# A change to a kernel

A Trainium2 kernel in raw Bass. Each change is traced through the code before it is run; then its result is given, and at the end why.

## The inputs

From the reference program:

~~~python
D_MODEL = 1024
BATCH = 1
SEQ = 512
DEPTH = 2
DEC_BATCH = 8
DEC_SEQ = 8
PAST_LEN = 1024
PAGE_SIZE = 128
HEAD_DIM = 64
MIX_WIDTH = D_MODEL
H_A = (MIX_WIDTH // 2) // HEAD_DIM
D_A = H_A * HEAD_DIM
D_B = MIX_WIDTH - D_A
G_B = 8
DG_B = D_B // G_B
H_C = (MIX_WIDTH // 2) // HEAD_DIM
D_C = H_C * HEAD_DIM
D_D = MIX_WIDTH - D_C
CHUNK = 128
QBLOCK = 128
CONV_W = 3
D_FF = 4 * D_MODEL
N_EVEN = (DEPTH + 1) // 2
N_ODD = DEPTH // 2
EPS = 1e-6
FORGET_BIAS = 2.0
EVEN_WIDTHS = (D_A, D_A, D_A, H_A, D_B, D_B)
ODD_WIDTHS = (D_C, D_C, D_C, D_D, D_D, D_D)
kernel_name = "fox_sgu_stickbreak_shortconv_decoder_step"
~~~

The reference program's inputs, by name, type and shape:

~~~text
x_prompt: float32 [1, 512, 1024]
x_sample: float32 [8, 8, 1024]
cache_fox_k: float32 [1, 80, 128, 8, 64]
cache_fox_v: float32 [1, 80, 128, 8, 64]
cache_fox_logf: float32 [1, 80, 128, 8]
cache_sb_k: float32 [1, 80, 128, 8, 64]
cache_sb_v: float32 [1, 80, 128, 8, 64]
state_conv: float32 [1, 8, 2, 512]
page_table: int32 [8, 8]
g_mix: float32 [2, 1024]
g_mlp: float32 [2, 1024]
g_final: float32 [1024]
w_up: float32 [2, 1024, 4096]
w_down: float32 [2, 4096, 1024]
w_in_even: float32 [1, 1024, 2568]
b_forget: float32 [1, 8]
sgu_g: float32 [1, 512]
sgu_b: float32 [1, 512]
w_spatial: float32 [1, 8, 128, 128]
b_spatial: float32 [1, 8, 128]
w_out_even: float32 [1, 1024, 1024]
w_in_odd: float32 [1, 1024, 3072]
conv_w: float32 [1, 3, 512]
w_out_odd: float32 [1, 1024, 1024]
~~~

## The kernel

This version passes the check below. Parts that the changes do not touch are left out, as marked.

~~~python
import concourse.bass as bass
from concourse import mybir
from contextlib import ExitStack
def trunk(nc, x_prompt, x_sample, cache_fox_k, cache_fox_v, cache_fox_logf, cache_sb_k, cache_sb_v, state_conv,
          page_table, g_mix, g_mlp, g_final, w_up, w_down, w_in_even, b_forget, sgu_g, sgu_b, w_spatial,
          b_spatial, w_out_even, w_in_odd, conv_w, w_out_odd,
          y_prompt, y_sample, p_fox_k, p_fox_v, p_fox_logf, p_sb_k, p_sb_v, p_conv,
          s_fox_k, s_fox_v, s_fox_logf, s_sb_k, s_sb_v, s_conv, s_sgu_v):
    F32, F32R, I32 = mybir.dt.float32, mybir.dt.float32r, mybir.dt.int32
    ALU, ACT, AX = mybir.AluOpType, mybir.ActivationFunctionType, mybir.AxisListType
    ds = bass.ds
    P = 128
    NP = x_prompt.shape[1]
    NB, NT = x_sample.shape[0], x_sample.shape[1]
    NS = NB * NT
    T = NP + NS
    TH = T // 2
    DM = x_prompt.shape[2]
    KT = DM // P
    TT = NP // P
    NH, HD = cache_fox_k.shape[3], cache_fox_k.shape[4]
    DA = NH * HD
    CT = DA // P
    POOL = cache_fox_k.shape[1]
    PG = page_table.shape[1]
    FG = w_up.shape[2] // DM
    GB = w_spatial.shape[1]
    QS = float(HD) ** -0.5
    EPS = 1e-6
    NEG = -1e30
    HT = NH * NT
    NCV = conv_w.shape[1]
    G_IN0, G_OUT0 = 0, 5 * CT
    G_MLP0 = G_OUT0 + KT
    G_IN1 = G_MLP0 + 2 * FG * KT
# ... lines 36 to 39 left out
    with ctx:
# ... lines 41 to 51 left out
        HH = place("HH", [P, KT, T], F32R)
        HL = place("HL", [P, KT, T], F32R)
# ... lines 54 to 57 left out
        R = place("R", [P, T], F32)
        SQS = place("SQS", [P, T], F32)
        TMP = place("TMP", [P, 2, T], F32)
        ident = place("ident", [P, P], F32)
# ... lines 62 to 64 left out
        after = place("after", [P, P], F32)
        after_r = place("after_r", [P, P], F32R)
        before = place("before", [P, P], F32)
# ... lines 68 to 76 left out
        vec = place("vec", [P, n_vec], F32)
# ... lines 78 to 83 left out
        small = place("small", [P, 96], F32)
# ... lines 85 to 90 left out
        VN = place("VN", [P, TT + 1, DA], F32)
# ... lines 92 to 98 left out
        WSN = place("WSN", [P, GB, P], F32, vr_addr)
        WST = place("WST", [P, GB, P], F32, vr_addr + 4096)
        g_row = place("g_row", [P, DA], F32, vr_addr + 8192)
        b_row = place("b_row", [P, DA], F32, vr_addr + 10240)
        bs_row = place("bs_row", [P, CT, P], F32, vr_addr + 12288)
        WBD = place("WBD", [NS, GB, NB, NT], F32, vr_addr + 14336)
        scratch = at[0]
        PB = place("PB", [P, 3 * CT, T], F32)
        KN = place("KN", [P, TT + 1, DA], F32)
        after_kn = at[0]
        GN = place("GN", [P, TT + 1, DA], F32)
# ... lines 110 to 115 left out
        UE = place("UE", [P, CT, 2 + NP], F32)
        SE = place("SE", [P, CT, NB, 2 + NT], F32)
# ... lines 118 to 129 left out
        S_ = place("S_", [P, SC], F32)
# ... lines 131 to 133 left out
        MX = place("MX", [P, NP - P], F32, l_addr + 2048)
# ... lines 135 to 145 left out
        B = [ctx.enter_context(nc.psum_tensor(f"B{i}", [P, 512], F32)) for i in range(4)]
        B4 = ctx.enter_context(nc.psum_tensor("B4", [P, 512], F32))
# ... lines 148 to 150 left out
        B = B + [B4, B5, B6, B7]
# ... lines 152 to 156 left out
        S = {}
# ... lines 158 to 171 left out
        for L in range(2):
            sems(f"nat_turned{L}", f"nat_dve{L}", f"nat_act{L}", *[f"k_in{L}_{i}" for i in range(4)], f"v_in{L}",
                 f"k_turned{L}", f"kt_copied{L}", f"v_used{L}", f"prompt_av{L}",
                 f"dec_out{L}", f"q_block{L}")
        sems("os_high", "os_low", "qk_high", "qk_low", "v_high", "v_low", "o_high", "o_low", "scores", "shifted", "probs", "p_high", "p_low", "dec_shifted", "dec_probs", "dec_av", "av_copied", "av_turned", "prompt_out",
             "biased", "max_step", "max_turned", "max_rows", "max_diag", "max_spread", "dec_biased",
             "dec_max_part", "dec_max_turned", "dec_max_rows", "dec_max_diag", "dec_max_spread", "rden", "dec_rden",
             "sb_abs", "sb_exp", "sb_ln", "sb_ls", "sb_min", "dsb_min", "sb_sp", "sp_high", "sp_low", "cum", "dsb_abs", "dsb_exp", "dsb_ln",
# ... lines 180 to 197 stand in the diff
        out_v = [w_out_even[0].rearrange("(k p) n -> p k n", p=P), w_out_odd[0].rearrange("(k p) n -> p k n", p=P)]
        FCOL = 3 * DA
        cache_k = [cache_fox_k, cache_sb_k]
        cache_v = [cache_fox_v, cache_sb_v]
# ... lines 202 to 216 stand in the diff
        N_STORES = 5 + 4 + 2
        block = ctx.enter_context(nc.Block())
        @block.sync
        def _(sp):
            sp.dma_start(XN[:, 0:TT, :], x_prompt[0].rearrange("(i p) d -> p i d", p=P)).then_inc(S["x_in"], 16)
            sp.dma_start(XN[0:NS, TT, :], x_sample.rearrange("b t d -> (b t) d")).then_inc(S["x_in"], 16)
            sp.dma_start(pages[0:1, :], page_table.rearrange("(o a) b -> o (a b)", o=1)).then_inc(S["pt_in"], 16)
            sp.dma_start(vec_rows[0:2 * KT, :], g_mix.rearrange("l (k p) -> (l k) p", p=P)).then_inc(S["vec_in"], 16)
            sp.dma_start(vec_rows[2 * KT:4 * KT, :], g_mlp.rearrange("l (k p) -> (l k) p", p=P)).then_inc(S["vec_in"], 16)
            sp.dma_start(vec_rows[4 * KT:5 * KT, :], g_final.rearrange("(k p) -> k p", p=P)).then_inc(S["vec_in"], 16)
            sp.dma_start(vec_rows[5 * KT:n_vec, :], conv_w[0].rearrange("w (k p) -> (w k) p", p=P)).then_inc(S["vec_in"], 16)
            sp.dma_start(bf[:, :], b_forget[0:1, :].partition_broadcast(P)).then_inc(S["small_in"], 16)
            def load_weights(view, col0):
                def body(g, i, u, more):
                    sp.wait_ge(S["w_low"], g + 1)
# ... lines 232 to 254 stand in the diff
                    sp.dma_start(KR[:, j % 4, :], cache_k[L][0][ds(v, 1)].rearrange("o p h d -> (o p) (h d)")
                                 ).then_inc(S[f"k_in{L}_{j % 4}"], 16)
                def load_v(s, first_wait):
                    for j in range(PG):
                        v = sp.value_load(pages[0:1, ds(s * PG + j, 1)], min_val=0, max_val=POOL - 1)
                        if j == 0 and first_wait:
                            sp.wait_ge(S["sgu_out"], 4)
                        if j == 0:
                            sp.wait_ge(S[f"v_used{L}"], s + 1)
# ... lines 264 to 270 stand in the diff
                with sp.Fori(1, NB - 1) as s:
                    for j in range(4, PG):
# ... lines 273 to 288 left out
        def _(pool):
# ... lines 290 to 310 left out
            for t, cmp, rows, base, fill in ((seq_upto, ALU.is_ge, slice(0, NS), 0, 0.0), (seq_upto, ALU.is_ge, slice(NS, P), 0, 0.0),
# ... lines 312 to 314 left out
                step(sel(out=t[rows], in_=t[rows], compare_op=cmp, fill=fill, base=base, pattern=[[NT, NB], [1, NT]], channel_multiplier=-1))
# ... lines 316 to 319 left out
                pool.dma_start(lf_raw[q:q + 1, :, :], cache_fox_logf[0][ds(v, 1)]).then_inc(S["lfp_in"], 16)
            for L in range(2):
# ... lines 322 to 347 stand in the diff
        @block.scalar
        def _(act):
            A = nc.scalar.activation
            nc.scalar.preload_act_table_set("natural_log_exp_and_others")
            act.sem_inc(S["evac_act"], 2)
            def cut_high(g):
                act.wait_ge(S[f"w_loaded{g % 2}"], 16 * (g // 2 + 1))
                if g > 1:
# ... lines 356 to 362 stand in the diff
                A(WH[1 - u][:], WR[1 - u][:], ACT.Copy).then_inc(S["w_high"], 1)
            def loads_after(g, u):
                return (g - u) * 8 + (16 if u == 0 else 32)
            def evac_in(tile_of):
                def body(g, i, u, more):
                    next_high(g, u, more)
                    act.wait_ge(S["unit_done"], g + 2)
                    A(tile_of(i)[:, 0:TH], B[2 * u][:, 0:TH], ACT.Copy).then_inc(S["evac_act"], 1)
                return body
# ... lines 372 to 377 left out
                act.sem_inc(S["evac_act"], 1)
            def evac_up(L, grp):
                m0 = L * FG * KT + grp * KT
                def body(g, i, u, more):
                    next_high(g, u, more)
                    act.wait_ge(S["unit_done"], g + 2)
                    act.wait_ge(S["evac_dve"], g + 1)
                    for h in range(2):
                        last = A(TMP[:, u, h * TH:(h + 1) * TH], B[2 * u + h][:, 0:TH], ACT.Relu)
                    last.then_inc(S["evac_act"], 1)
                    act.wait_ge(S["relu_squared"], i + (m0 + 1))
                    A(ffH[grp % 2][:, ds(i, 1), :], TMP[:, u, :], ACT.Copy).then_inc(S["ff_high"], 1)
# ... lines 390 to 404 left out
            cut_high(0)
            cut_high(1)
            norm(0)
            act.wait_ge(S["wf_in"], 16)
            A(WFH[:], WF[:], ACT.Copy).then_inc(S["wf_high"], 1)
            for L in range(2):
# ... lines 411 to 446 stand in the diff
                act.wait_ge(S[f"nat_dve{L}"], n_nat_dve)
                act.wait_ge(S[f"q_block{L}"], 1)
                def stage_qk(it):
                    A(qH[:], PA[:, ds(it, 1), 0:NP].rearrange("p o t -> p (o t)"), ACT.Copy, scale=QS)
                    A(kH[:], PA[:, ds(it + CT, 1), 0:NP].rearrange("p o t -> p (o t)"), ACT.Copy).then_inc(S["qk_high"], 1)
# ... lines 452 to 547 left out
                for n, (kind, grp) in enumerate(MLP_ORDER):
                    last = L == 1 and n == len(MLP_ORDER) - 1
                    body = evac_up(L, grp) if kind == "up" else evac_sq if grp == FG - 1 else evac_none
# ... lines 551 to 554 left out
        def _(dve):
            V = nc.vector
            dve.sem_inc(S["evac_dve"], 2)
            dve.sem_inc(S["w_low"], 2)
            def cut_low(g, u):
# ... lines 560 to 566 stand in the diff
                    next_low(g, u, more)
                    dve.wait_ge(S["unit_done"], g + 2)
                    V.tensor_copy(tile_of(i)[:, TH:T], B[2 * u + 1][:, 0:TH]).then_inc(S["evac_dve"], 1)
                return body
            def evac_add(squares):
                def body(g, i, u, more):
                    next_low(g, u, more)
                    dve.wait_ge(S["unit_done"], g + 2)
                    for h in range(2):
                        x = X[:, ds(i, 1), h * TH:(h + 1) * TH].rearrange("p o t -> p (o t)")
                        last = V.tensor_tensor(x, B[2 * u + h][:, 0:TH], x, ALU.add)
                    last.then_inc(S["evac_dve"], 1)
                    if squares:
                        dve.wait_ge(S["evac_act"], g + 3)
                        V.tensor_tensor(SQS[:], SQS[:], TMP[:, u, :], ALU.add).then_inc(S["sum_step"], 1)
                return body
            def evac_up(L, grp):
                m0 = L * FG * KT + grp * KT
                def body(g, i, u, more):
                    next_low(g, u, more)
                    dve.wait_ge(S["evac_act"], g + 3)
                    V.tensor_tensor(TMP[:, u, :], TMP[:, u, :], TMP[:, u, :], ALU.mult).then_inc(S["relu_squared"], 1)
                    dve.wait_ge(S["ff_high"], i + (m0 + 1))
                    V.tensor_tensor(ffL[grp % 2][:, ds(i, 1), :], TMP[:, u, :].unsqueeze(1),
                                    ffH[grp % 2][:, ds(i, 1), :].bitcast(F32), ALU.subtract).then_inc(S["evac_dve"], 1)
# ... lines 592 to 627 left out
            cut_low(0, 0)
            cut_low(1, 1)
            norm(0)
            dve.wait_ge(S["wf_high"], 1)
            V.tensor_tensor(WFL[:], WF[:], WFH[:].bitcast(F32), ALU.subtract).then_inc(S["wf_low"], 1)
            for L in range(2):
# ... lines 634 to 640 stand in the diff
                    for j in range(PG - 2, -1, -1):
                        dve.wait_ge(S["lf_suffix_step"], PG - 1 - j)
                        V.tensor_tensor(lf_suf[:, :, :, j], lf_suf[:, :, :, j + 1], lf_pos[:, :, :, j + 1], ALU.add).then_inc(S["lf_suffix_step"], 1)
                    dve.wait_ge(S["lf_suffix_step"], PG)
                    V.memset(small[:, 95:96], 0.0).then_inc(S["lf_suffixed"], 1)
                    dve.wait_ge(S["f_turned"], 1)
                    dve.wait_ge(S["small_in"], 16)
                    V.tensor_tensor(LF[:, 0], B[6][:, 0:(TT + 1) * NH].rearrange("p (i h) -> p i h", h=NH),
                                    bf[:].unsqueeze(1).broadcast_to([P, TT + 1, NH]), ALU.add).then_inc(S["f_biased"], 1)
# ... lines 650 to 665 stand in the diff
                    dve.wait_ge(S["ws_turned"], 1)
                    for h in range(2):
# ... lines 668 to 727 stand in the diff
                        last = V.tensor_tensor(SE[:, c, :, 2:2 + NT], PB[:, CT + c, NP:T].rearrange("p (b t) -> p b t", t=NT),
                                               PB[:, 2 * CT + c, NP:T].rearrange("p (b t) -> p b t", t=NT), ALU.mult)
                    last.then_inc(S["ue_set"], 1)
                    dve.wait_ge(S["ue_set"], 1)
                    V.tensor_copy(tail[:, :, 0:2], UE[:, :, NP:NP + 2])
# ... lines 733 to 758 stand in the diff
                    dve.wait_ge(S["stored"], 16 * 5)
                else:
                    dve.wait_ge(S["stored"], 16 * 9)
# ... lines 762 to 872 left out
                def step(s, it, e, more):
# ... lines 874 to 907 left out
                    for f in range(2):
                        rf = slice(HD * f, HD * f + HD)
                        src = B4[rf, 2 * P:3 * P].rearrange("p (c r) -> p c r", c=CT)[:, :, f * NT:(f + 1) * NT]
# ... lines 911 to 933 left out
                for n, (kind, grp) in enumerate(MLP_ORDER):
                    last = L == 1 and n == len(MLP_ORDER) - 1
                    body = evac_up(L, grp) if kind == "up" else evac_add(grp == FG - 1)
# ... lines 937 to 942 left out
                V.tensor_copy(XN[0:NS, TT, k * P:(k + 1) * P], B[2 * (k % 2) + 1][0:NS, 0:P]).then_inc(S["y_copied"], 1)
        @block.tensor
        def _(pe):
            M = nc.tensor.matmul
            TR = nc.tensor.transpose
            pe.sem_inc(S["unit_done"], 1)
# ... lines 949 to 953 left out
            def unit(hi, lo, also=None):
                def body(g, i, u, more):
                    pe.wait_ge(S["w_low"], g + 3)
                    pe.wait_ge(S["evac_act"], g + 1)
                    pe.wait_ge(S["evac_dve"], g + 1)
                    for k in range(KT):
                        for n, (w, x) in enumerate(((WH, hi), (WH, lo), (WL, hi))):
                            for h in range(2):
                                last = M(B[2 * u + h][:, 0:TH], w[u][:, k, :], x[:, k, h * TH:(h + 1) * TH],
                                         start=(k == 0 and n == 0), stop=(k == KT - 1 and n == 2))
                    last.then_inc(S["unit_done"], 1)
                return body
# ... lines 966 to 989 left out
            for k in range(KT):
                if k >= 2:
                    pe.wait_ge(S["x_copied"], k - 1)
                for i in range(TT):
                    TR(B[2 * (k % 2)][:, i * P:(i + 1) * P], XN[:, i, k * P:(k + 1) * P], ident[:])
                TR(B[2 * (k % 2) + 1][:, 0:NS], XN[0:NS, TT, k * P:(k + 1) * P], ident[0:NS, 0:NS]).then_inc(S["x_turned"], 1)
            rms(0, "x_summed", KT)
            for L in range(2):
# ... lines 998 to 1004 stand in the diff
                        last = TR(B[7][:, h * NB * PG:(h + 1) * NB * PG], lf_raw[:, :, h], ident[0:NB * PG, 0:NB * PG])
                    last.then_inc(S["lf_turned"], 1)
                    pe.wait_ge(S["wf_low"], 1)
                    for k in range(KT):
                        for n, (w, x) in enumerate(((WFH, HH), (WFH, HL), (WFL, HH))):
# ... lines 1010 to 1013 left out
                    pe.wait_ge(S["lf_suffixed"], 1)
                    flat = lambda t: t[:].rearrange("p h b j -> p (h b j)")
                    M(B[7][:, :], after[:], flat(lf_pos), start=True, stop=False)
                    M(B[7][:, :], ones[:], flat(lf_suf), start=False, stop=True).then_inc(S["lf_tail"], 1)
                    pe.wait_ge(S["f_copied"], 1)
                    for i in range(TT + 1):
# ... lines 1020 to 1038 stand in the diff
                            M(B[5][:, i * NH:(i + 1) * NH], (upto if ii == i else ones)[:], LF[:, 3, ii, :], start=(ii == 0), stop=(ii == i))
# ... lines 1040 to 1070 stand in the diff
                else:
                    pe.wait_ge(S["conv_low"], CT)
# ... lines 1073 to 1075 left out
                QR = 32
# ... lines 1077 to 1107 left out
                def ahead(s):
                    if L == 0:
                        pe.wait_ge(S["max_step"], s * (TT - 1) + (TT - 1))
                        for i in range(TT):
                            src = S_[:, 0:P] if i == 0 else MX[:, (i - 1) * P:i * P]
# ... lines 1113 to 1123 left out
                def step(s, it, e, more):
# ... lines 1125 to 1166 left out
                    for c in range(CT):
                        o = c * QW
                        rows = slice(c * QR, (c + 1) * QR)
# ... lines 1170 to 1199 left out
                for n, (kind, grp) in enumerate(MLP_ORDER):
                    if kind == "up":
                        first = 2 if n == 0 else 0
# ... lines 1203 to 1238 left out
~~~

## The check

Each version is built for the chip and then run in the instruction-level simulator with its race detector on. The run must end, and the outputs must be finite and agree with the reference within bounds. A version can fail by a data race, a semaphore race, a deadlock, NaN or inf, wrong values, a read of memory that it has not written, or a refusal by the build. The simulator fills memory that was never written with NaN and refuses most reads of bytes that still belong to an earlier tile.

## Change 1, to the kernel above

~~~diff
--- before.py
+++ after.py
@@ -180,18 +180,18 @@
              "dsb_sp", "dsb_masked", "dec_suffix", "dec_cum")
         NORM_G = [0, 2 * KT, KT, 3 * KT, 4 * KT]
         CONV_V = 5 * KT
-        def unit_loop(eng, body, g0, n, last_plain=False, first_plain=False):
+        def unit_loop(eng, body, g0, n, last_plain=False, first_plain=False, i0=0):
             first = 2 if first_plain else 0
             for u in range(first):
-                body(g0 + u, u, u, u == 1)
+                body(g0 + u, i0 + u, u, "second" if u == 0 else None)
             turns = (n - first) // 2 - (1 if last_plain else 0)
             with eng.Fori(0, turns) as it:
                 for u in range(2):
-                    body(it * 2 + (g0 + first + u), it * 2 + (first + u), u, True)
+                    body(it * 2 + (g0 + first + u), it * 2 + (i0 + first + u), u, "next")
             if last_plain:
                 for u in range(2):
                     i = n - 2 + u
-                    body(g0 + i, i, u, u == 0)
+                    body(g0 + i, i0 + i, u, "next" if u == 0 else None)
         up_v = [w_up[l].rearrange("(k p) n -> p k n", p=P) for l in range(2)]
         dn_v = [w_down[l].rearrange("(g k p) n -> g p k n", p=P, k=KT) for l in range(2)]
         in_v = [w_in_even[0].rearrange("(k p) n -> p k n", p=P), w_in_odd[0].rearrange("(k p) n -> p k n", p=P)]
@@ -202,15 +202,22 @@
         MLP_ORDER = [("up", 0), ("up", 1), ("down", 0), ("up", 2), ("down", 1), ("up", 3), ("down", 2), ("down", 3)]
         G_IN, G_OUT, G_MLP = [G_IN0, G_IN1], [G_OUT0, G_OUT1], [G_MLP0, G_MLP1]
         n_b = [2 * CT, 3 * CT]
-        NAT = [[("k", i) for i in range(TT + 1)] + [("v", i) for i in range(TT + 1)] + [("g", i) for i in range(TT + 1)],
+        G_QKV = [G_IN[L] + n_b[L] for L in range(2)]
+        NG = TT + 1
+        NAT = [[("g", i) for i in range(TT + 1)] + [("k", i) for i in range(TT + 1)] + [("v", i) for i in range(TT + 1)],
                [("k", i) for i in range(TT + 1)] + [("v", i) for i in range(TT + 1)]]
         def pa_tile(i):
             return PA[:, ds(i, 1), :].rearrange("p o t -> p (o t)")
         def pb_tile(i):
             return PB[:, ds(i, 1), :].rearrange("p o t -> p (o t)")
+        def nat_counts(L, kind):
+            n = max(n for n, (k, i) in enumerate(NAT[L]) if k == kind) + 1
+            return (n + 1) // 2, n // 2
         def nat_src(kind, c, i):
             t = {"k": PA[:, CT + c, :], "v": PA[:, 2 * CT + c, :], "g": PB[:, CT + c, :]}[kind]
             return t[:, i * P:min((i + 1) * P, T)]
+        def nat_bank(L, n):
+            return B[4 + n % 2] if L == 0 and n < NG else B[n % 4]
         def nat_dst(kind, i):
             t = {"k": KN, "v": VN, "g": GN}[kind]
             return t[:, i, :] if i < TT else t[0:NS, i, :]
@@ -232,23 +239,13 @@
                     sp.dma_start(WR[u][:, :, :], view[:, :, ds(i * P + col0, P)]).then_inc(S[f"w_loaded{u}"], 16)
                 return body
             for L in range(2):
+                side = FCOL + (NH if L == 0 else 0)
+                for u in range(2):
+                    load_weights(in_v[L], side)(G_IN[L] + u, u, u, None)
                 if L == 0:
-                    for u in range(2):
-                        load_weights(in_v[L], 0)(G_IN[L] + u, u, u, True)
                     sp.dma_start(WF[:, :, :], in_v[0][:, :, FCOL:FCOL + P]).then_inc(S["wf_in"], 16)
-                    unit_loop(sp, load_weights(in_v[L], 2 * P), G_IN[L] + 2, 3 * CT - 2)
-                else:
-                    unit_loop(sp, load_weights(in_v[L], 0), G_IN[L], 3 * CT)
-                unit_loop(sp, load_weights(in_v[L], FCOL + (NH if L == 0 else 0)), G_IN[L] + 3 * CT, n_b[L])
-                if L == 0:
-                    sp.wait_ge(S["lf_suffixed"], 1)
-                    sp.wait_ge(S["d_past"], 1)
-                    sp.dma_start(WSN[:, :, :], w_spatial[0].rearrange("g t s -> t g s")).then_inc(S["sgu_in"], 16)
-                    sp.dma_start(g_row[:, :], sgu_g[0:1, :].partition_broadcast(P)).then_inc(S["sgu_in"], 16)
-                    sp.dma_start(b_row[:, :], sgu_b[0:1, :].partition_broadcast(P)).then_inc(S["sgu_in"], 16)
-                    for g in range(GB):
-                        sp.dma_start(bs_row[HD * (g % 2):HD * (g % 2) + HD, g // 2, :],
-                                     b_spatial[0, g:g + 1, :].partition_broadcast(HD)).then_inc(S["sgu_in"], 16)
+                unit_loop(sp, load_weights(in_v[L], side + 2 * P), G_IN[L] + 2, n_b[L] - 2)
+                unit_loop(sp, load_weights(in_v[L], 0), G_QKV[L], 3 * CT)
                 def load_k(s, j):
                     v = sp.value_load(pages[0:1, ds(s * PG + j, 1)], min_val=0, max_val=POOL - 1)
                     sp.wait_ge(S[f"k_turned{L}"], s * PG + (j + 1))
@@ -264,7 +261,7 @@
                         sp.dma_start(VR[:, j, :], cache_v[L][0][ds(v, 1)].rearrange("o p h d -> (o p) (h d)")
                                      ).then_inc(S[f"v_in{L}"], 16)
                 for u in range(2):
-                    load_weights(out_v[L], 0)(G_OUT[L] + u, u, u, True)
+                    load_weights(out_v[L], 0)(G_OUT[L] + u, u, u, None)
                 for j in range(PG + 4):
                     load_k(j // PG, j % PG)
                 load_v(0, L == 0)
@@ -322,26 +319,33 @@
                 tk_p, tk_s = ((p_fox_k, s_fox_k), (p_sb_k, s_sb_k))[L]
                 tv_p, tv_s = ((p_fox_v, s_fox_v), (p_sb_v, s_sb_v))[L]
                 if L == 0:
+                    pool.wait_ge(S["lf_suffixed"], 1)
+                    pool.wait_ge(S["d_past"], 1)
+                    pool.dma_start(WSN[:, :, :], w_spatial[0].rearrange("g t s -> t g s")).then_inc(S["sgu_in"], 16)
+                    pool.dma_start(g_row[:, :], sgu_g[0:1, :].partition_broadcast(P)).then_inc(S["sgu_in"], 16)
+                    pool.dma_start(b_row[:, :], sgu_b[0:1, :].partition_broadcast(P)).then_inc(S["sgu_in"], 16)
+                    for g8 in range(GB):
+                        pool.dma_start(bs_row[HD * (g8 % 2):HD * (g8 % 2) + HD, g8 // 2, :],
+                                       b_spatial[0, g8:g8 + 1, :].partition_broadcast(HD)).then_inc(S["sgu_in"], 16)
                     pool.wait_ge(S["f_logf"], 1)
                     pool.dma_start(p_fox_logf[0, 0].rearrange("(i p) h -> p i h", p=P), LF[:, 3, 0:TT, :]).then_inc(S["stored"], 16)
                     pool.dma_start(s_fox_logf[0].rearrange("b t h -> (b t) h"), LF[NS:P, 3, TT, :]).then_inc(S["stored"], 16)
-                pool.wait_ge(S[f"nat_dve{L}"], 3)
-                pool.wait_ge(S[f"nat_act{L}"], 2)
-                pool.dma_start(tk_p[0, 0].rearrange("(i p) h d -> p i (h d)", p=P), KN[:, 0:TT, :]).then_inc(S["stored_kn"], 16)
-                pool.dma_start(tk_s[0].rearrange("b t h d -> (b t) (h d)"), KN[0:NS, TT, :]).then_inc(S["stored_kn"], 16)
-                pool.wait_ge(S[f"nat_dve{L}"], 5)
-                pool.wait_ge(S[f"nat_act{L}"], 5)
-                pool.dma_start(tv_p[0, 0].rearrange("(i p) h d -> p i (h d)", p=P), VN[:, 0:TT, :]).then_inc(S["stored"], 16)
-                pool.dma_start(tv_s[0].rearrange("b t h d -> (b t) (h d)"), VN[0:NS, TT, :]).then_inc(S["stored"], 16)
-                if L == 0:
                     pool.wait_ge(S["ln_done"], 1)
                     pool.dma_start(s_sgu_v[0].rearrange("b t d -> (b t) d"), GN[0:NS, TT, :]).then_inc(S["stored"], 16)
-                if L == 1:
-                    pool.wait_ge(S["nat_act1"], 5)
+                else:
+                    pool.wait_ge(S["unit_done"], G_IN1 + 1)
                     pool.dma_start(prev_n[0:2 * NB, :], state_conv[0].rearrange("b r d -> (b r) d")).then_inc(S["state_in"], 16)
                     pool.wait_ge(S["tail_copied"], 1)
                     pool.dma_start(p_conv[0, 0], tail_n[0:2, :]).then_inc(S["stored"], 16)
                     pool.dma_start(s_conv[0].rearrange("b r d -> (b r) d"), tail_n[2:2 + 2 * NB, :]).then_inc(S["stored"], 16)
+                pool.wait_ge(S[f"nat_dve{L}"], nat_counts(L, "k")[0])
+                pool.wait_ge(S[f"nat_act{L}"], nat_counts(L, "k")[1])
+                pool.dma_start(tk_p[0, 0].rearrange("(i p) h d -> p i (h d)", p=P), KN[:, 0:TT, :]).then_inc(S["stored_kn"], 16)
+                pool.dma_start(tk_s[0].rearrange("b t h d -> (b t) (h d)"), KN[0:NS, TT, :]).then_inc(S["stored_kn"], 16)
+                pool.wait_ge(S[f"nat_dve{L}"], nat_counts(L, "v")[0])
+                pool.wait_ge(S[f"nat_act{L}"], nat_counts(L, "v")[1])
+                pool.dma_start(tv_p[0, 0].rearrange("(i p) h d -> p i (h d)", p=P), VN[:, 0:TT, :]).then_inc(S["stored"], 16)
+                pool.dma_start(tv_s[0].rearrange("b t h d -> (b t) (h d)"), VN[0:NS, TT, :]).then_inc(S["stored"], 16)
             pool.wait_ge(S["y_copied"], KT)
             pool.dma_start(y_prompt[0].rearrange("(i p) d -> p i d", p=P), XN[:, 0:TT, :]).then_inc(S["stored"], 16)
             pool.dma_start(y_sample.rearrange("b t d -> (b t) d"), XN[0:NS, TT, :]).then_inc(S["stored"], 16)
@@ -356,7 +360,9 @@
                     act.wait_ge(S["unit_done"], g)
                 A(WH[g % 2][:], WR[g % 2][:], ACT.Copy).then_inc(S["w_high"], 1)
             def next_high(g, u, more):
-                if not more:
+                if more == "second":
+                    cut_high(g + 2)
+                if more != "next":
                     return
                 act.wait_ge(S[f"w_loaded{1 - u}"], loads_after(g, u))
                 act.wait_ge(S["unit_done"], g + 1)
@@ -411,36 +417,42 @@
                 if L == 1:
                     cut_high(G_IN[1] + 1)
                     norm(2)
-                unit_loop(act, evac_in(pa_tile), G_IN[L], 3 * CT, first_plain=True)
+                def copy_natural(n0, n1):
+                    for n in range(n0, n1):
+                        if n % 2 == 1:
+                            kind, i = NAT[L][n]
+                            act.wait_ge(S[f"nat_turned{L}"], n + 1)
+                            rows = P if i < TT else NS
+                            A(nat_dst(kind, i), nat_bank(L, n)[0:rows, :], ACT.Copy).then_inc(S[f"nat_act{L}"], 1)
+                unit_loop(act, evac_in(pb_tile), G_IN[L], n_b[L], first_plain=True)
                 if L == 0:
                     act.wait_ge(S["lf_turned"], 1)
                     A(lf_pos[:].rearrange("p h b j -> p (h b j)"), B7[:, :], ACT.Copy).then_inc(S["lf_copied"], 1)
                     act.wait_ge(S["f_logits"], 1)
                     A(FT[:, 0:TH], B4[0:NH, 0:TH], ACT.Copy)
                     A(FT[:, TH:T], B5[0:NH, 0:TH], ACT.Copy).then_inc(S["f_copied"], 1)
-                unit_loop(act, evac_in(pb_tile), G_IN[L] + 3 * CT, n_b[L])
-                if L == 0:
                     act.wait_ge(S["f_biased"], 1)
                     A(LF[:, 1], LF[:, 0], ACT.Abs).then_inc(S["f_abs"], 1)
                     act.wait_ge(S["f_abs"], 1)
                     A(LF[:, 2], LF[:, 1], ACT.Exp, scale=-1.0).then_inc(S["f_exp"], 1)
                     act.wait_ge(S["f_exp"], 1)
                     A(LF[:, 1], LF[:, 2], ACT.Ln, bias=1.0).then_inc(S["f_ln"], 1)
-                for n, (kind, i) in enumerate(NAT[L]):
-                    if n % 2 == 1:
-                        act.wait_ge(S[f"nat_turned{L}"], n + 1)
-                        rows = P if i < TT else NS
-                        A(nat_dst(kind, i), B[n % 4][0:rows, :], ACT.Copy).then_inc(S[f"nat_act{L}"], 1)
-                if L == 0:
+                    copy_natural(0, NG)
+                    unit_loop(act, evac_in(pa_tile), G_QKV[L], 2)
                     act.wait_ge(S["ln_var"], 1)
                     rstd = small[:, 50:50 + TT + 1]
                     A(rstd, rstd, ACT.Ln).then_inc(S["ln_scale"], 1)
                     act.wait_ge(S["ln_scale"], 1)
                     A(rstd, rstd, ACT.Exp, scale=-0.5).then_inc(S["ln_scale"], 1)
+                    unit_loop(act, evac_in(pa_tile), G_QKV[L] + 2, 3 * CT - 2, i0=2)
+                else:
+                    unit_loop(act, evac_in(pa_tile), G_QKV[L], 3 * CT)
                 name = "sgu" if L == 0 else "conv"
                 for c in range(CT):
                     act.wait_ge(S[f"{name}_out"], c + 1)
-                    A(HH[:, CT + c, :], TMP[:, c % 2, :], ACT.Copy).then_inc(S[f"{name}_high"], 1)
+                    A(HH[:, CT + c, :], PB[:, c, :], ACT.Copy).then_inc(S[f"{name}_high"], 1)
+                    if c == 1:
+                        copy_natural(NG if L == 0 else 0, len(NAT[L]))
                 cut_high(G_OUT[L] + 1)
                 n_nat_act = len(NAT[L]) // 2
                 n_nat_dve = len(NAT[L]) - n_nat_act
@@ -560,7 +572,9 @@
                 dve.wait_ge(S["w_high"], g + 1)
                 V.tensor_tensor(WL[u][:], WR[u][:], WH[u][:].bitcast(F32), ALU.subtract).then_inc(S["w_low"], 1)
             def next_low(g, u, more):
-                if more:
+                if more == "second":
+                    cut_low(g + 2, u)
+                if more == "next":
                     cut_low(g + 1, 1 - u)
             def evac_in(tile_of):
                 def body(g, i, u, more):
@@ -634,7 +648,14 @@
                 if L == 1:
                     cut_low(G_IN[1] + 1, 1)
                     norm(2)
-                unit_loop(dve, evac_in(pa_tile), G_IN[L], 3 * CT, first_plain=True)
+                unit_loop(dve, evac_in(pb_tile), G_IN[L], n_b[L], first_plain=True)
+                def copy_natural(n0, n1):
+                    for n in range(n0, n1):
+                        if n % 2 == 0:
+                            kind, i = NAT[L][n]
+                            dve.wait_ge(S[f"nat_turned{L}"], n + 1)
+                            rows = P if i < TT else NS
+                            V.tensor_copy(nat_dst(kind, i), nat_bank(L, n)[0:rows, :]).then_inc(S[f"nat_dve{L}"], 1)
                 if L == 0:
                     dve.wait_ge(S["lf_copied"], 1)
                     V.memset(lf_suf[:, :, :, PG - 1:PG], 0.0).then_inc(S["lf_suffix_step"], 1)
@@ -650,16 +671,44 @@
                     dve.wait_ge(S["lf_tail"], 1)
                     V.tensor_copy(D_past[:].rearrange("p b j h -> p (b j) h"),
                                   B7[:, :].rearrange("p (h n) -> p n h", h=NH)).then_inc(S["d_past"], 1)
-                unit_loop(dve, evac_in(pb_tile), G_IN[L] + 3 * CT, n_b[L])
                 if L == 0:
                     dve.wait_ge(S["f_ln"], 1)
                     V.scalar_tensor_tensor(LF[:, 3], LF[:, 0], 0.0, LF[:, 1], ALU.min, ALU.subtract).then_inc(S["f_logf"], 1)
-                for n, (kind, i) in enumerate(NAT[L]):
-                    if n % 2 == 0:
-                        dve.wait_ge(S[f"nat_turned{L}"], n + 1)
-                        rows = P if i < TT else NS
-                        V.tensor_copy(nat_dst(kind, i), B[n % 4][0:rows, :]).then_inc(S[f"nat_dve{L}"], 1)
-                if L == 0:
+                    copy_natural(0, NG)
+                tiles = [(i, P if i < TT else NS) for i in range(TT + 1)]
+                def ln_stats():
+                    V.memset(small[:, 0:96], 1.0).then_inc(S["ln_step"], 1)
+                    dve.wait_ge(S["ln_step"], 1)
+                    dve.wait_ge(S["nat_act0"], NG // 2)
+                    for i, rows in tiles:
+                        last = V.bn_stats(small[0:rows, 16 + 6 * i:22 + 6 * i], GN[0:rows, i, :])
+                    last.then_inc(S["ln_step"], 1)
+                def ln_moments():
+                    dve.wait_ge(S["ln_step"], 2)
+                    for i, rows in tiles:
+                        last = V.bn_aggr(small[0:rows, 2 * i:2 * i + 2], small[0:rows, 16 + 6 * i:22 + 6 * i])
+                    last.then_inc(S["ln_step"], 1)
+                    dve.wait_ge(S["ln_step"], 3)
+                    var = small[:, 0:2 * TT + 2].rearrange("p (i w) -> p i w", w=2)[:, :, 1]
+                    V.tensor_scalar(small[:, 50:50 + TT + 1], var, EPS, None, ALU.add).then_inc(S["ln_var"], 1)
+                def ln_scale():
+                    dve.wait_ge(S["ln_scale"], 2)
+                    for i, rows in tiles:
+                        last = V.tensor_scalar(GN[0:rows, i, :], GN[0:rows, i, :], small[0:rows, 2 * i:2 * i + 1],
+                                               small[0:rows, 50 + i:51 + i], ALU.subtract, ALU.mult)
+                    last.then_inc(S["ln_step"], 1)
+                def ln_gain():
+                    dve.wait_ge(S["ln_step"], 4)
+                    dve.wait_ge(S["sgu_in"], 16 * (3 + GB))
+                    for i, rows in tiles:
+                        last = V.tensor_tensor(GN[0:rows, i, :], GN[0:rows, i, :], g_row[0:rows, :], ALU.mult)
+                    last.then_inc(S["ln_step"], 1)
+                def ln_bias():
+                    dve.wait_ge(S["ln_step"], 5)
+                    for i, rows in tiles:
+                        last = V.tensor_tensor(GN[0:rows, i, :], GN[0:rows, i, :], b_row[0:rows, :], ALU.add)
+                    last.then_inc(S["ln_done"], 1)
+                def mask_spatial():
                     dve.wait_ge(S["F_sums"], 1)
                     V.tensor_scalar(F_neg[:].rearrange("p i h -> p (i h)"), B[5][:, 0:TT * NH], -1.0, None, ALU.mult)
                     V.tensor_scalar(Fn_neg[:], B[5][0:NS, 64:64 + NH], -1.0, None, ALU.mult).then_inc(S["F_set"], 1)
@@ -668,60 +717,28 @@
                         last = V.tensor_tensor(WST[:, 4 * h:4 * h + 4, :], B[6 + h][:, :].rearrange("p (g t) -> p g t", t=P),
                                                upto[:].unsqueeze(1).broadcast_to([P, 4, P]), ALU.mult)
                     last.then_inc(S["ws_masked"], 1)
+                def spread_spatial():
                     dve.wait_ge(S["rep_done"], 1)
                     rep = B[4][0:NS, 0:GB * NT].rearrange("p (g t) -> p g t", t=NT)
                     for b in range(NB):
                         last = V.tensor_scalar(WBD[:, :, b, :], rep, seq_same[:, b:b + 1], None, ALU.mult)
                     last.then_inc(S["bd_set"], 1)
-                    n_ln = 0
-                    def ln(ins):
-                        nonlocal n_ln
-                        n_ln += 1
-                        ins.then_inc(S["ln_step"], 1)
-                        dve.wait_ge(S["ln_step"], n_ln)
-                    ln(V.memset(small[:, 0:96], 1.0))
-                    dve.wait_ge(S["nat_act0"], 7)
-                    dve.wait_ge(S["sgu_in"], 16 * (3 + GB))
-                    for i in range(TT + 1):
-                        rows = P if i < TT else NS
-                        last = V.bn_stats(small[0:rows, 16 + 6 * i:22 + 6 * i], GN[0:rows, i, :])
-                    ln(last)
-                    for i in range(TT + 1):
-                        rows = P if i < TT else NS
-                        last = V.bn_aggr(small[0:rows, 2 * i:2 * i + 2], small[0:rows, 16 + 6 * i:22 + 6 * i])
-                    ln(last)
-                    var = small[:, 0:2 * TT + 2].rearrange("p (i w) -> p i w", w=2)[:, :, 1]
-                    V.tensor_scalar(small[:, 50:50 + TT + 1], var, EPS, None, ALU.add).then_inc(S["ln_var"], 1)
-                    dve.wait_ge(S["ln_scale"], 2)
-                    for i in range(TT + 1):
-                        rows = P if i < TT else NS
-                        last = V.tensor_scalar(GN[0:rows, i, :], GN[0:rows, i, :], small[0:rows, 2 * i:2 * i + 1],
-                                               small[0:rows, 50 + i:51 + i], ALU.subtract, ALU.mult)
-                    ln(last)
-                    for i in range(TT + 1):
-                        rows = P if i < TT else NS
-                        last = V.tensor_tensor(GN[0:rows, i, :], GN[0:rows, i, :], g_row[0:rows, :], ALU.mult)
-                    ln(last)
-                    for i in range(TT + 1):
-                        rows = P if i < TT else NS
-                        last = V.tensor_tensor(GN[0:rows, i, :], GN[0:rows, i, :], b_row[0:rows, :], ALU.add)
-                    last.then_inc(S["ln_done"], 1)
-                    for c in range(CT):
-                        dve.wait_ge(S["mixed"], c + 1)
-                        t = TMP[:, c % 2, :]
-                        V.tensor_tensor(t[:, 0:NP].rearrange("p (i t) -> p i t", t=P), B[c][:, :].rearrange("p (i t) -> p i t", t=P),
-                                        bs_row[:, c, :].unsqueeze(1).broadcast_to([P, TT, P]), ALU.add)
-                        V.tensor_tensor(t[:, NP:T].rearrange("p (b t) -> p b t", t=NT),
-                                        B[5][:, c * NS:(c + 1) * NS].rearrange("p (b t) -> p b t", t=NT),
-                                        bs_row[:, c, 0:NT].unsqueeze(1).broadcast_to([P, NB, NT]), ALU.add).then_inc(S["sgu_step"], 1)
-                        dve.wait_ge(S["sgu_step"], c + 1)
-                        V.tensor_tensor(t, t, PB[:, c, :], ALU.mult).then_inc(S["sgu_out"], 1)
-                        dve.wait_ge(S["sgu_high"], c + 1)
-                        V.tensor_tensor(HL[:, CT + c, :], t, HH[:, CT + c, :].bitcast(F32), ALU.subtract).then_inc(S["sgu_low"], 1)
-                    n_branch = CT
-                else:
+                def gate(c):
+                    dve.wait_ge(S["mixed"], c + 1)
+                    t = TMP[:, c % 2, :]
+                    V.tensor_tensor(t[:, 0:NP].rearrange("p (i t) -> p i t", t=P), B[4 + 2 * (c % 2)][:, :].rearrange("p (i t) -> p i t", t=P),
+                                    bs_row[:, c, :].unsqueeze(1).broadcast_to([P, TT, P]), ALU.add)
+                    V.tensor_tensor(t[:, NP:T].rearrange("p (b t) -> p b t", t=NT),
+                                    B[5 + 2 * (c % 2)][:, 0:NS].rearrange("p (b t) -> p b t", t=NT),
+                                    bs_row[:, c, 0:NT].unsqueeze(1).broadcast_to([P, NB, NT]), ALU.add).then_inc(S["sgu_step"], 1)
+                    dve.wait_ge(S["sgu_step"], c + 1)
+                    V.tensor_tensor(PB[:, c, :], t, PB[:, c, :], ALU.mult).then_inc(S["sgu_out"], 1)
+                def conv_rows():
+                    dve.wait_ge(S["evac_dve"], G_QKV[1] + 2)
+                    dve.wait_ge(S["evac_act"], G_QKV[1] + 2)
                     V.memset(UE[:, :, 0:2], 0.0)
                     V.tensor_tensor(UE[:, :, 2:2 + NP], PB[:, CT:2 * CT, 0:NP], PB[:, 2 * CT:3 * CT, 0:NP], ALU.mult)
+                def conv_sample_rows():
                     dve.wait_ge(S["state_turned"], 1)
                     for c in range(CT):
                         V.tensor_copy(SE[:, c, :, 0:2], B[4][:, c * 2 * NB:(c + 1) * 2 * NB].rearrange("p (b r) -> p b r", r=2))
@@ -733,26 +750,41 @@
                     for c in range(CT):
                         last = V.tensor_copy(tail[:, c, 2:2 + 2 * NB].rearrange("p (b r) -> p b r", r=2), SE[:, c, :, NT:NT + 2])
                     last.then_inc(S["tail_set"], 1)
+                def conv_state_out():
                     dve.wait_ge(S["tail_turned"], 1)
                     V.tensor_copy(tail_n[:], B[5][0:2 + 2 * NB, :]).then_inc(S["tail_copied"], 1)
-                    n_cv = 0
-                    for c in range(CT):
-                        t = TMP[:, c % 2, :]
-                        tp, ts = t[:, 0:NP], t[:, NP:T].rearrange("p (b t) -> p b t", t=NT)
-                        for j in range(NCV):
-                            w = vec[:, CONV_V + j * CT + c:CONV_V + j * CT + c + 1]
-                            up, us = UE[:, c, j:j + NP], SE[:, c, :, j:j + NT]
-                            if j == 0:
-                                V.tensor_scalar(tp, up, w, None, ALU.mult)
-                                V.tensor_scalar(ts, us, w, None, ALU.mult).then_inc(S["conv_step"], 1)
-                            else:
-                                V.scalar_tensor_tensor(tp, up, w, tp, ALU.mult, ALU.add)
-                                V.scalar_tensor_tensor(ts, us, w, ts, ALU.mult, ALU.add).then_inc(S["conv_step"], 1)
-                            n_cv += 1
-                            dve.wait_ge(S["conv_step"], n_cv)
-                        V.tensor_tensor(t, t, PB[:, c, :], ALU.mult).then_inc(S["conv_out"], 1)
-                        dve.wait_ge(S["conv_high"], c + 1)
-                        V.tensor_tensor(HL[:, CT + c, :], t, HH[:, CT + c, :].bitcast(F32), ALU.subtract).then_inc(S["conv_low"], 1)
+                def conv(c):
+                    t = TMP[:, c % 2, :]
+                    tp, ts = t[:, 0:NP], t[:, NP:T].rearrange("p (b t) -> p b t", t=NT)
+                    for j in range(NCV):
+                        w = vec[:, CONV_V + j * CT + c:CONV_V + j * CT + c + 1]
+                        up, us = UE[:, c, j:j + NP], SE[:, c, :, j:j + NT]
+                        if j == 0:
+                            V.tensor_scalar(tp, up, w, None, ALU.mult)
+                            V.tensor_scalar(ts, us, w, None, ALU.mult).then_inc(S["conv_step"], 1)
+                        else:
+                            V.scalar_tensor_tensor(tp, up, w, tp, ALU.mult, ALU.add)
+                            V.scalar_tensor_tensor(ts, us, w, ts, ALU.mult, ALU.add).then_inc(S["conv_step"], 1)
+                        dve.wait_ge(S["conv_step"], c * NCV + j + 1)
+                    V.tensor_tensor(PB[:, c, :], t, PB[:, c, :], ALU.mult).then_inc(S["conv_out"], 1)
+                if L == 0:
+                    steps = {0: ln_stats, 1: ln_moments, 2: ln_scale, 4: ln_gain, 5: ln_bias, 6: mask_spatial,
+                             8: spread_spatial, 10: lambda: gate(0), 11: lambda: gate(1)}
+                else:
+                    steps = {0: conv_rows, 2: conv_sample_rows, 4: conv_state_out,
+                             5: lambda: conv(0), 6: lambda: conv(1), 7: lambda: conv(2), 8: lambda: conv(3)}
+                for i in range(3 * CT):
+                    evac_in(pa_tile)(G_QKV[L] + i, i, i % 2, "next")
+                    if i in steps:
+                        steps[i]()
+                if L == 0:
+                    gate(2)
+                    gate(3)
+                copy_natural(NG if L == 0 else 0, len(NAT[L]))
+                name = "sgu" if L == 0 else "conv"
+                for c in range(CT):
+                    dve.wait_ge(S[f"{name}_high"], c + 1)
+                    V.tensor_tensor(HL[:, CT + c, :], PB[:, c, :], HH[:, CT + c, :].bitcast(F32), ALU.subtract).then_inc(S[f"{name}_low"], 1)
                 cut_low(G_OUT[L] + 1, 1)
                 dve.wait_ge(S["stored_kn"], 32 * (L + 1))
                 if L == 0:
@@ -998,7 +1030,17 @@
                 if L == 1:
                     rms(2, "sum_step", 2 * KT)
                 pair_after_norm(2 * L, G_IN[L])
-                unit_loop(pe, unit(HH, HL), G_IN[L] + 2, 3 * CT - 2)
+                unit_loop(pe, unit(HH, HL), G_IN[L] + 2, n_b[L] - 2)
+                def natural(n0, n1, apart):
+                    for n in range(n0, n1):
+                        if n >= n0 + apart:
+                            pe.wait_ge(S[f"nat_dve{L}" if n % 2 == 0 else f"nat_act{L}"], (n - apart) // 2 + 1)
+                        kind, i = NAT[L][n]
+                        for c in range(CT):
+                            src = nat_src(kind, c, i)
+                            rows = P if i < TT else NS
+                            last = TR(nat_bank(L, n)[0:rows, c * P:(c + 1) * P], src, ident[:])
+                        last.then_inc(S[f"nat_turned{L}"], 1)
                 if L == 0:
                     pe.wait_ge(S["lfp_in"], 16 * NB * PG)
                     for h in range(NH):
@@ -1020,19 +1062,12 @@
                         c0 = i * P if i < TT else T - P
                         last = TR(B[6][:, i * NH:(i + 1) * NH], FT[:, c0:c0 + P], ident[0:NH, 0:NH])
                     last.then_inc(S["f_turned"], 1)
-                unit_loop(pe, unit(HH, HL), G_IN[L] + 3 * CT, n_b[L])
-                g_last = G_IN[L] + 3 * CT + n_b[L] - 1
-                pe.wait_ge(S["evac_act"], g_last + 3)
-                pe.wait_ge(S["evac_dve"], g_last + 3)
-                for n, (kind, i) in enumerate(NAT[L]):
-                    if n >= 4:
-                        pe.wait_ge(S[f"nat_dve{L}" if n % 2 == 0 else f"nat_act{L}"], (n - 4) // 2 + 1)
-                    for c in range(CT):
-                        src = nat_src(kind, c, i)
-                        rows = P if i < TT else NS
-                        last = TR(B[n % 4][0:rows, c * P:(c + 1) * P], src, ident[:])
-                    last.then_inc(S[f"nat_turned{L}"], 1)
                 if L == 0:
+                    pe.wait_ge(S["evac_act"], G_QKV[0] + 2)
+                    pe.wait_ge(S["evac_dve"], G_QKV[0] + 2)
+                    natural(0, NG, 2)
+                    unit_loop(pe, unit(HH, HL), G_QKV[0], 6)
+                    pe.wait_ge(S["nat_act0"], NG // 2)
                     pe.wait_ge(S["f_logf"], 1)
                     for i in range(TT):
                         for ii in range(i + 1):
@@ -1040,31 +1075,47 @@
                     M(B[5][0:NS, 64:64 + NH], seq_upto[NS:P].rearrange("p b t -> p (b t)"), LF[NS:P, 3, TT, :],
                       start=True, stop=True).then_inc(S["F_sums"], 1)
                     pe.wait_ge(S["sgu_in"], 16 * (3 + GB))
+                    pe.wait_ge(S["d_past"], 1)
                     for g in range(GB):
                         last = TR(B[6 + g // 4][:, (g % 4) * P:(g % 4 + 1) * P], WSN[:, g, :], ident[:])
                     last.then_inc(S["ws_turned"], 1)
+                    unit_loop(pe, unit(HH, HL), G_QKV[0] + 6, 2)
                     pe.wait_ge(S["ws_masked"], 1)
                     M(B[4][0:NS, 0:GB * NT], step_rep[:].rearrange("p b t -> p (b t)"), WST[0:NT, :, 0:NT], start=True, stop=True).then_inc(S["rep_done"], 1)
+                    unit_loop(pe, unit(HH, HL), G_QKV[0] + 8, 2)
                     pe.wait_ge(S["bd_set"], 1)
                     pe.wait_ge(S["ln_done"], 1)
-                    for c in range(CT):
+                    def mix(c):
+                        if c >= 2:
+                            pe.wait_ge(S["sgu_step"], c - 1)
                         for e in range(2):
                             g = 2 * c + e
                             r = slice(HD * e, HD * e + HD)
                             for i in range(TT):
-                                M(B[c][r, i * P:(i + 1) * P], GN[:, i, g * HD:(g + 1) * HD], WST[:, g, :], start=True, stop=True)
-                            last = M(B[5][r, c * NS:(c + 1) * NS], GN[0:NS, TT, g * HD:(g + 1) * HD],
+                                M(B[4 + 2 * (c % 2)][r, i * P:(i + 1) * P], GN[:, i, g * HD:(g + 1) * HD], WST[:, g, :], start=True, stop=True)
+                            last = M(B[5 + 2 * (c % 2)][r, 0:NS], GN[0:NS, TT, g * HD:(g + 1) * HD],
                                      WBD[:, g].rearrange("p b t -> p (b t)"), start=True, stop=True)
-                    last.then_inc(S["mixed"], CT)
+                        last.then_inc(S["mixed"], 1)
+                    mix(0)
+                    mix(1)
+                    unit_loop(pe, unit(HH, HL), G_QKV[0] + 10, 2)
+                    mix(2)
+                    mix(3)
                 else:
+                    unit_loop(pe, unit(HH, HL), G_QKV[1], 2)
                     pe.wait_ge(S["state_in"], 16)
                     for c in range(CT):
                         last = TR(B[4][:, c * 2 * NB:(c + 1) * 2 * NB], prev_n[0:2 * NB, c * P:(c + 1) * P], ident[0:2 * NB, 0:2 * NB])
                     last.then_inc(S["state_turned"], 1)
+                    unit_loop(pe, unit(HH, HL), G_QKV[1] + 2, 2)
                     pe.wait_ge(S["tail_set"], 1)
                     for c in range(CT):
                         last = TR(B[5][0:2 + 2 * NB, c * P:(c + 1) * P], tail[:, c, :], ident[:])
                     last.then_inc(S["tail_turned"], 1)
+                    unit_loop(pe, unit(HH, HL), G_QKV[1] + 4, 3 * CT - 4)
+                pe.wait_ge(S["evac_act"], G_OUT[L] + 2)
+                pe.wait_ge(S["evac_dve"], G_OUT[L] + 2)
+                natural(NG if L == 0 else 0, len(NAT[L]), 4)
                 pe.wait_ge(S[f"q_block{L}"], 2)
                 if L == 0:
                     pe.wait_ge(S["sgu_low"], CT)
~~~

### Trace

1. Hunks in order.
- `unit_loop`: `more` becomes "second"/"next"/None, plus `i0`.
- `G_QKV`, `NG`, reordered `NAT`, `nat_counts`, `nat_bank` (B4/B5 for the first five at L=0).
- sync: side-column weights come first, then QKV; sgu DMAs leave this queue.
- gpsimd: sgu DMAs arrive, stores are reordered, `prev_n` waits on `unit_done`.
- scalar and vector: `next_high`/`next_low`; side units first; natural copies split; `PB[:, c]` replaces TMP as branch result; layer norm, gate and conv interleaved with QKV evacuation.
- tensor: units, transposes and mixes interleaved; mix banks B4/B5 and B6/B7.

2. Constants: CT=4, KT=8, TT=4, T=576, TH=288, NB=PG=GB=8. G_IN0=0, G_OUT0=20, G_MLP0=28, G_IN1=92, G_OUT1=116. `n_b`=[8,12], so `G_QKV`=[8,104]. All starts are even, so parity u matches WR/WH/WL slots.

3. Weight order. Sync loads side tiles 0 and 1, then `side + 2 * P` with i=0..5, giving tiles 2..7. QKV then takes tiles 0..11 at column 0, units 8..19. The evacuations agree: `pb_tile` for units 0..7, `pa_tile` afterwards. At L=1 units 92..103 are side and 104..115 are QKV. The scalar split at L=0 uses `i0=2` with g0=10, so unit 10 lands in PA tile 2. Columns and destinations match.

4. Does cutting unit 2 inside body 0 overwrite live weights? `cut_high(2)` waits `w_loaded0`>=32 and `unit_done`>=2. The counter starts at 1, so unit 0 is finished. `cut_low(2, 0)` waits `w_high`>=3, hence WL[0] is free too. Body 1 has None, and loop body g=2 with "next" cuts 3. No unit is skipped or cut twice. The load of unit 2 waits `w_low`>=3, supplied by `cut_low(0, 0)`, so there is no cycle. At g=28 the same count gives `unit_done`>=30, which unit 28 reaches. With `last_plain`, u=0 is "next", as True was.

5. Natural transposes of g. After unit 7, `evac_act` and `evac_dve` are 2+8=10, equal to `G_QKV[0] + 2`; both halves of PB are present. B4/B5 were read by the FT copies, closed by `pe.wait_ge(S["f_copied"], 1)`. n=0 uses B4, n=1 B5; n=2 waits `nat_dve0`>=1, n=3 waits `nat_act0`>=1, n=4 waits `nat_dve0`>=2. Each wait covers the earlier occupant of that bank. Vector reaches its copies after `f_ln`; scalar produces that after `f_turned`, issued before these transposes. No circular wait.

6. Layer norm. `ln_stats` at i=0 waits its memset and `nat_act0`>=2 (n=1,3); vector's own copies precede the completed memset. `ln_step` runs 1 memset, 2 stats, 3 aggregate, 4 scale, 5 gain, and each consumer waits for the right number. Scalar processes QKV i=0,1, then waits `ln_var`. Could vector need scalar's next cut first? At i=1 vector needs w_high for unit 10, which scalar cut in its i=1 body. Vector reaches `ln_moments`; the cut for unit 11 is needed only at i=2, after `ln_var`. This closes.

7. The sgu inputs. Gpsimd waits `lf_suffixed` and `d_past` before writing WSN onward, as sync did. The gain waits all 11 DMAs, 176. Per the Trainium skill's DMA page, the full count means the data landed, and intermediate values are unsafe; no intermediate count is used here. Plain SBUF DMAs are legal from this queue.

8. Tensor order at L=0: QKV indices 0..5, F_sums in B5, WSN transposes in B6/B7, indices 6,7, rep in B4, indices 8,9, mixes 0,1, indices 10,11, mixes 2,3. F_sums follows `nat_act0`>=2, so B5 is read out. B7 is protected by `d_past`; B6's earlier read precedes `f_logf`. Vector's mask at i=6 needs only work ahead of unit 6 on the tensor queue. `ws_masked` closes B4's natural reads (vector is FIFO) and B5/B6/B7. Spread at i=8 produces `bd_set`; `ln_done` comes at i=5.

9. Gate/mix reuse. mix(0) writes B4/B5, mix(1) B6/B7. mix(2) waits `sgu_step`>=1, attached to gate(0)'s second PSUM read; mix(3) waits 2. The PSUM page makes bank × quadrant the collision unit: the same bank is never concurrently written and read here. Gate(0) follows evacuation i=10; mix(0) was queued before unit 10. Gates 2 and 3 come after all evacuations. TMP reuse by gate(2) is after a completed `sgu_step` wait in gate(1), later than gate(0)'s multiply. `PB[:, c]` includes scalar's half; vector's `nat_turned` wait carries the tensor engine's `evac_act` wait.

10. Does writing HH[CT+c] damage unit 11? `sgu_out` 1 can arrive before unit 11 ends. Scalar, however, first completes its whole QKV loop, including `unit_done` for unit 11. HL is written after vector's i=11 body. Both close.

11. Remaining natural tiles. The tensor engine waits evacuation counts 22 (118 at L=1). At L=0, n=5..14 use B1,B2,B3,B0,...; n=9 waits `nat_act0`>=3 (n=1,3,5), n=10 waits `nat_dve0`>=4 (n=0,2,4,6). Scalar starts after c==1, needing only gates 0,1; vector has gates 2,3 behind mixes already queued. Tensor waits for neither high result before transposing. No deadlock. `nat_counts`: L=0 k (5,5), v (8,7); L=1 k (3,2), v (5,5). Store counts remain 5 and 9, so `stored` still fits.

12. The V cache DMA waits `sgu_out`>=4. That implies bs_row reads and mixed=4, hence WST/WBD reads, are over; WSN, g_row and b_row finished earlier.

13. Conv. At i=0 `conv_rows` waits both counts>=106, units through 103. State transposes sit after QKV index 1, conv_sample_rows at i=2; tail transposes sit after index 3, `conv_state_out` at i=4. All producers precede the unit vector has just evacuated. conv(0..3) use `conv_step` 1..12; UE reads follow `ue_set`. B4/B5 have no competing use in these units. `unit_done`>=93 means unit 91 ended, so MLP matmul reads are over before `prev_n` is written.

14. Are earlier writes of PB, GN and `prev_n` compatible with overlays? PB now precedes the tensor engine's WFH, WFL and lf_raw reads. Lines 92 to 98 and 110 to 115, and the placements of those buffers, are left out, so an overlap is neither shown nor excluded. The removed `n_branch` has no printed use; any use in omitted lines cannot be settled.

15. The printed banks, counts and queue orders close. The riskiest printed access is mix(2) reusing B4/B5 while gates read; `pe.wait_ge(S["sgu_step"], c - 1)` closes it. The remaining risk is an unseen overlay with the earlier PB or GN writes. The forecast is a pass.

Verdict before the run: it passes the check (chance of passing: 73 in 100).

### Result

The version passed the check.

## Why change 1 passed

A near version failed with a data race:

~~~text
RaceCondition: Single-core race (core 0)
READ(PB_104) without proper synchronization with prior op WRITE(PB_104) which is DVE instruction #729, but this READ is only synchronized with DVE instructions through #728.
Prior Instruction I-6451 : DVE TensorCopy out=[dt.float32@PB_104_set:R[DVE_tmp_6460][[6912, 128], [1, 288]]] in=[dt.float32@B3_set:[[512, 128], [1, 288]]]  update:S[evac_dve]++1
Current Instruction I-6469 : DVE TensorTensor out=[dt.float32@UE_111_set+2:[[2056, 128], [514, 4], [1, 512]]] in=[dt.float32@PB_104_set+2304:[[6912, 128], [576, 4], [1, 512]], dt.float32@PB_104_set+4608:[[6912, 128], [576, 4], [1, 512]]] op=AluOpType.mult 
~~~

From that version to this one:

~~~diff
--- before.py
+++ after.py
@@ -347,4 +347,5 @@
                 pool.dma_start(tv_p[0, 0].rearrange("(i p) h d -> p i (h d)", p=P), VN[:, 0:TT, :]).then_inc(S["stored"], 16)
                 pool.dma_start(tv_s[0].rearrange("b t h d -> (b t) (h d)"), VN[0:NS, TT, :]).then_inc(S["stored"], 16)
+            pool.wait_ge(S["y_copied"], KT)
             pool.dma_start(y_prompt[0].rearrange("(i p) d -> p i d", p=P), XN[:, 0:TT, :]).then_inc(S["stored"], 16)
             pool.dma_start(y_sample.rearrange("b t d -> (b t) d"), XN[0:NS, TT, :]).then_inc(S["stored"], 16)
@@ -734,4 +735,6 @@
                     V.tensor_tensor(PB[:, c, :], t, PB[:, c, :], ALU.mult).then_inc(S["sgu_out"], 1)
                 def conv_rows():
+                    dve.wait_ge(S["evac_dve"], G_QKV[1] + 2)
+                    dve.wait_ge(S["evac_act"], G_QKV[1] + 2)
                     V.memset(UE[:, :, 0:2], 0.0)
                     V.tensor_tensor(UE[:, :, 2:2 + NP], PB[:, CT:2 * CT, 0:NP], PB[:, 2 * CT:3 * CT, 0:NP], ALU.mult)
~~~

The likeliest break is `conv_rows`, which now runs during the QKV evacuations. It reads `PB[:, CT:2 * CT, 0:NP]` and `PB[:, 2 * CT:3 * CT, 0:NP]`. Vector writes columns 288 to 575 of each PB tile and scalar writes 0 to 287. The last side unit is 103.

`conv_rows` follows the evacuation of unit 104. That evacuation waits for `unit_done` 106, and unit 104 had waited on `evac_dve` only for g+1 = 105, which covers evacuations through 102. Vector's own write for unit 103 stayed uncovered. The message says this: prior instruction I-6451, `update:S[evac_dve]++1`, reader I-6469, synchronized only through #728, one short of #729.

`dve.wait_ge(S["evac_dve"], G_QKV[1] + 2)` asks for 106 = 2 + 104, so unit 103 is included. The `evac_act` wait asks the same of scalar's half. The deciding rule comes from the message: program order on vector does not order a read after a write. The VectorE page says likewise that DRAIN does not make it safe.

In the old kernel, natural copies came before this read, and their transposes waited for `g_last + 3` = 118 on both counts.

On a chip (not run), the reported pair is likely harmless: other vector instructions lie between, and that page measured one as enough.

The trace in hindsight. The forecast was right. Step 13 decided it: it gives the `conv_rows` waits as 106, "units through 103", which recounts correctly. It did not say why `unit_done` alone falls one evacuation short, and step 15 named mix(2) as the riskiest access instead. 

Step 14 rested on left-out placements. The pass settles, for the simulator only, its doubt about overlays under the earlier PB and GN writes, and its doubt about an unseen use of `n_branch`.

To carry over. When a consumer moves from after a full drain into a pipelined evacuation loop, count which write its inherited waits actually cover. A producer that waits only for the slot two units back leaves the newest same-engine write uncovered.
